# A change to a kernel

A Trainium2 kernel in raw Bass. Each change is traced through the code before it is run; then its result is given, and at the end why.

## The inputs

From the reference program:

~~~python
D_MODEL = 1024
BATCH = 1
SEQ = 2048
DEPTH = 2
DEC_BATCH = 8
DEC_SEQ = 8
PAST_LEN = 16384
PAGE_SIZE = 128
N_EVEN = (DEPTH + 1) // 2
N_ODD = DEPTH // 2
RET_HEADS = 4
RET_DK = 64
RET_DV = 128
RET_CHUNK = 64
RET_ROPE_BASE = 10000.0
RET_Q = RET_HEADS * RET_DK
RET_V = RET_HEADS * RET_DV
RWKV_HEADS = 8
RWKV_N = 64
RWKV_W = RWKV_HEADS * RWKV_N
RWKV_LORA_W = 64
RWKV_LORA_A = 64
RWKV_GN_EPS = 64e-5
SHIFT_W = 3 * RWKV_W + RWKV_LORA_W + RWKV_LORA_A
GDN_HEADS = 8
GDN_DK = 128
GDN_DV = 128
GDN_CONV = 4
GDN_CHUNK = 64
GDN_QK = GDN_HEADS * GDN_DK
GDN_VW = GDN_HEADS * GDN_DV
GDN_QKV = 2 * GDN_QK + GDN_VW
E_IN = 2 * RET_Q + 2 * RET_V + SHIFT_W + RWKV_W
E_MIX = RET_V + RWKV_W
O_IN = GDN_QKV + GDN_VW + 2 * GDN_HEADS
O_MIX = GDN_VW
NORM_EPS = 1e-6
L2_EPS = 1e-12
kernel_name = 'hybrid_retention_rwkv7_gdn_step'
~~~

The reference program's inputs, by name, type and shape:

~~~text
x_prompt: float32 [1, 2048, 1024]
x_sample: float32 [8, 8, 1024]
state_ret: float32 [1, 8, 4, 64, 128]
state_rwkv: float32 [1, 8, 8, 64, 64]
state_shift: float32 [1, 8, 1664]
state_gdn: float32 [1, 8, 8, 128, 128]
state_conv: float32 [1, 8, 3, 3072]
norm_e: float32 [1, 1024]
w_in_e: float32 [1, 1024, 3712]
rwkv_mu: float32 [1, 1664]
rwkv_w0: float32 [1, 512]
rwkv_w2: float32 [1, 64, 512]
rwkv_a0: float32 [1, 512]
rwkv_a2: float32 [1, 64, 512]
rwkv_kk: float32 [1, 512]
rwkv_ka: float32 [1, 512]
rwkv_rk: float32 [1, 8, 64]
rwkv_ln_w: float32 [1, 512]
rwkv_ln_b: float32 [1, 512]
ret_norm_w: float32 [1, 512]
w_out_e: float32 [1, 1024, 1024]
norm_o: float32 [1, 1024]
w_in_o: float32 [1, 1024, 4112]
gdn_conv_w: float32 [1, 4, 3072]
gdn_a_log: float32 [1, 8]
gdn_dt_bias: float32 [1, 8]
gdn_norm_w: float32 [1, 128]
w_out_o: float32 [1, 1024, 1024]
final_norm: float32 [1024]
~~~

## The kernel

This version passes the check below. Parts that the changes do not touch are left out, as marked.

~~~python
import concourse.bass as bass
import numpy as np
from concourse import mybir
from contextlib import ExitStack
F32 = mybir.dt.float32
F32R = mybir.dt.float32r
ALU = mybir.AluOpType
ACT = mybir.ActivationFunctionType
AXX = mybir.AxisListType.X
P = 128
D = 1024
KD = D // P
SEQ, DEC_B, DEC_T = 2048, 8, 8
NS = DEC_B * DEC_T
PT = SEQ // P
# ... lines 16 to 45 left out
def project_phase(nc, name, x, norm_row, w_in, tok_cols, gated, ch_blocks, tok_out, ch_out, taps, mix):
# ... lines 47 to 50 left out
    PARTS = 4
# ... lines 52 to 57 left out
    with ctx:
        def sb(n, shape):
            return ctx.enter_context(nc.sbuf_tensor(f"{name}_{n}", shape, F32))
        def sem(n):
            return new_semaphore(nc, sems, f"{name}_{n}")
# ... lines 63 to 134 left out
        READ, counts = {}, [0, 0]
# ... lines 136 to 301 left out
        def _(dve):
# ... lines 303 to 315 left out
            def split_weights(u, which=slice(0, PARTS)):
                n = units[u][1]
                for i, r, ks in parts(u)[which]:
                    dve.wait_ge(s_wh, r + 1)
                    nc.vector.tensor_tensor(w_lo[u % BUFS][:, ks, 0:n].bitcast(F32R), raw[r % RAW][:, :, 0:n],
                                            w_hi[u % BUFS][:, ks, 0:n], ALU.subtract).then_inc(s_ws, 1)
# ... lines 322 to 427 left out
def bc1(ap, n):
    shape = list(ap.shape)
    return ap.unsqueeze(1).to_broadcast([shape[0], n] + shape[1:])
LEVELS = [1 << j for j in range(7)]
CK = 64
# ... lines 433 to 456 left out
Q = 32
def block_tables():
    t = np.arange(Q)
    eye = np.eye(Q, dtype=np.float32)
    off = [((t[:, None] // (2 * b) == t[None, :] // (2 * b)) & (t[:, None] // b % 2 == 1) & (t[None, :] // b % 2 == 0))
           .astype(np.float32) for b in LEVELS[:5]]
    return np.tile(np.concatenate([off[0].T + eye] + [o + eye for o in off[1:]] + [eye], 1), (P // Q, 1))
# ... lines 464 to 470 stand in the diff
def seq_table():
    t = np.arange(P)
    return np.stack([t // DEC_T == q for q in range(DEC_B)], 1).astype(np.float32)
def rotary_table():
    half = RDK // 2
    step = np.arange(half, dtype=np.float32) * (np.float32(1.0) / np.float32(half - 1))
# ... lines 477 to 484 left out
def mix_even_phase(nc, t_in, out):
    ctx = ExitStack()
    sems = []
    with ctx:
        def sb(n, shape):
            return ctx.enter_context(nc.sbuf_tensor(f"me_{n}", shape, F32))
        def sem(n):
            return new_semaphore(nc, sems, f"me_{n}")
        H = WH
# ... lines 494 to 499 left out
        w_hi = sb("w_hi", [P, KD, D])
        w_lo = sb("w_lo", [P, KD // 2, D])
# ... lines 502 to 508 stand in the diff
        seqs = sb("seqs", [P, DEC_B])
        seq4 = sb("seq4", [P, DEC_B // 2])
# ... lines 511 to 533 left out
        IL = sb("IL", [P, H, CK])
        ILc = sb("ILc", [P, H, Q])
        TA = sb("TA", [P, H, 2, Q])
        XA = sb("XA", [P, H, Q])
        TF = sb("TF", [P, H, CK])
# ... lines 539 to 581 left out
        A_, B_, C_, D_, BX, BY, BC = bk[3], bk[4], bk[2], bk[6], bk[7], bk[1], (bk[0], bk[5])
# ... lines 583 to 586 left out
        s_c = [sem(f"constants{j}_loaded") for j in range(3)]
# ... lines 588 to 592 left out
        s_wl = [sem(f"output_weights{j}_rest_stored") for j in range(KD)]
# ... lines 594 to 598 left out
        s_x = sem("x_loaded")
        s_tab = sem("sample_tables_loaded")
# ... lines 601 to 607 stand in the diff
            "mg0_ready mg1_ready mg_read "
            "diagonals_copied rhs_ready rhs_copied u_ready wv_ready y_ready y_copied delta0_ready delta1_ready fac_ready state_new "
            "centered y_squared stats_ready roots_ready rstd_ready gates_weighted ret_mixed mixed mix_turned mixT_rounded0 mixT_rounded1 mixT_written0 mixT_written1 "
            "h0_ready h_ready h_stored").split()}
        s_px = sem("X_ready")
        s_pxc = sem("X_masked")
        s_pt = sem("T_ready")
        s_ptc = sem("T_written")
        s_pass = sem("waits_passed")
        s_so = sem("states_stored")
        s_smr = [sem(f"sample_ret_state{j}_loaded") for j in range(2)]
        s_smp = sem("sample_wk_state_loaded")
        s_zq = sem("sample_queries_cleared")
# ... lines 621 to 633 left out
        def levels_of(n):
            return [b for b in LEVELS[1:] if b < (DEC_T if n == PT else CK)]
        LV = [sum(len(levels_of(i)) for i in range(n)) for n in range(NT + 1)]
        def level_count(n, b):
            return LV[n] + levels_of(n).index(b) + 1 if b in levels_of(n) else None
        def await_(eng, name, n):
            if n >= 0:
                eng.wait_ge(E[name], n + 1)
        def await_chunk(eng, name, t, c):
            if t >= 0:
                eng.wait_ge(E[name], 2 * t + c + 1)
        def rows_of(c):
            return slice(CK * c, CK * c + CK)
# ... lines 647 to 657 left out
        def _(sp):
            def load_xs(q):
                await_(sp, "factors_turned", q - 2)
                await_(sp, "bonus_in", q - 2)
# ... lines 662 to 668 left out
            def load_constants(j):
                for dst, src in CONSTANTS[j]:
                    sp.dma_start(dst, src).then_inc(s_c[j], 16)
# ... lines 672 to 703 left out
            for p, t, n, m, q in STEPS:
# ... lines 705 to 746 left out
                if t == PT:
                    await_chunk(sp, "state_new", PT - 1, 1)
# ... lines 749 to 758 left out
                if m == PT - 1:
                    await_(sp, "decays_ready", m)
# ... lines 761 to 768 left out
        def _(pool):
            def mul(o, a, b):
                return nc.gpsimd.tensor_tensor(o, a, b, ALU.mult)
            def weigh_gates(t):
# ... lines 773 to 777 left out
                await_(pool, "mixed", t - 1)
# ... lines 779 to 782 left out
                nc.gpsimd.tensor_tensor(bt, bt, rows[:, 2 * W:3 * W], ALU.add)
            def gate_bonus(t):
# ... lines 785 to 792 stand in the diff
            def state_decays(m):
                await_(pool, "exps_ready", m)
                await_chunk(pool, "state_new", m - 3, 1)
# ... lines 796 to 802 left out
                last_op.then_inc(E["fac_ready"], 1)
            def bonus(m):
                await_(pool, "k_ready", m)
                await_(pool, "sums_ready", m - 1)
                mul(z[:], xs[m % 2][:, 0:4, :], kf[:])
                pool.drain()
                mul(z[:], z[:], bc(par[:, 16:20], P)).then_inc(E["bonus_in"], 1)
# ... lines 810 to 817 stand in the diff
                mul(osb[:], osb[:], bc(rstd[:, 8:12], RDV))
                pool.drain()
                await_(pool, "mix_turned", t - 1)
                mul(mix[:, 0:W], flat(osb[:]), g[:, 0:W]).then_inc(E["ret_mixed"], 1)
# ... lines 822 to 828 stand in the diff
                r = [rt[:, k].rearrange("p (h c) -> p h c", h=8) for k in range(4)]
# ... lines 830 to 844 left out
            def ret_by_sequence(h):
                if h == 0:
                    await_chunk(pool, "delta0_ready", PT - 1, 1)
                    await_chunk(pool, "delta1_ready", PT - 1, 1)
# ... lines 849 to 852 left out
                mul(vmr[h], bc1(tv[PT % 2][0:NS, h * RDV:(h + 1) * RDV], 4), bc(seq4[0:NS], RDV)).then_inc(s_mr, 1)
            def values_by_sequence(h):
# ... lines 855 to 859 left out
                mul(val4[h], bc1(tokV[0][0:NS, h, :], 4), bc(seq4[0:NS], WN)).then_inc(s_v4, 1)
# ... lines 861 to 867 stand in the diff
            for j in range(2):
                pool.wait_ge(s_c[j], 16 * N_C[j])
            pool.wait_ge(s_setup, 2)
            for p, t, n, m, q in STEPS:
                if t == 0:
# ... lines 873 to 891 stand in the diff
                    await_(pool, "sums_ready", PT)
                    nc.gpsimd.memset(QST[:], 0.0).then_inc(s_zq, 1)
                    await_(pool, "mixed", t)
# ... lines 895 to 902 left out
        def _(act):
            def A(o, i, f, **kw):
                return nc.scalar.activation(o, i, f, **kw)
            def low_rank_input(q):
                act.wait_ge(s_lin[q % 2], 16 * (q // 2 + 1))
                lin = xs[q % 2][0:64, NSH - 1, :]
                A(lin, lin, ACT.Tanh).then_inc(E["lin_ready"], 1)
            def low_rank(q):
                await_(act, "factors_ready", q - 1)
# ... lines 912 to 916 left out
                last_op.then_inc(E["tanh_ready"], 1)
            def log_decays(m):
                A(th[:, 0], th[:, 0], ACT.Identity, scale=LW_SCALE, bias=fix[:, 16:17]).then_inc(E["lw_ready"], 1)
            def key_factors(m):
                await_(act, "factors_ready", m - 1)
# ... lines 922 to 930 stand in the diff
                else:
# ... lines 932 to 937 left out
                last_op.then_inc(E["exps_ready"], 1)
            def squared_keys(m):
                await_(act, "kk_raw", m)
                await_(act, "sums_ready", m - 1)
                A(sq[:], kkr[:], ACT.Square).then_inc(E["squares_ready"], 1)
# ... lines 943 to 946 left out
            def squared_outputs(t):
                await_(act, "centered", t)
                A(yq[:], yb[:], ACT.Square).then_inc(E["y_squared"], 1)
# ... lines 950 to 953 left out
            def turned_q_k(n):
                await_(act, "qk_turned", n)
                await_(act, "q_scaled", n - 1)
                A(qkT[:], heads(C_, P), ACT.Copy).then_inc(E["qkT_written"], 1)
            def right_side(t, c):
                at = rows_of(c)
                await_chunk(act, "rhs_ready", t, c)
                A(rhs[at], heads(A_, WN)[at], ACT.Copy).then_inc(E["rhs_copied"], 1)
            def outputs_of_values(t):
                await_(act, "y_ready", t)
                await_(act, "mixed", t - 1)
                A(yb[0:CK], heads(C_, WN)[CK:P], ACT.Copy)
                A(yb[CK:P], heads(C_, WN)[0:CK], ACT.Copy).then_inc(E["y_copied"], 1)
            def token_major(m):
                await_(act, "factors_turned", m)
                await_chunk(act, "delta0_ready", m - 2, 1)
                await_chunk(act, "delta1_ready", m - 2, 1)
# ... lines 971 to 974 left out
            def outputs_of_retention(n):
                await_(act, "ret_ready", n)
                await_(act, "ret_mixed", n - 1)
                A(osb[:], heads(A_, RDV), ACT.Copy).then_inc(E["o_copied"], 1)
# ... lines 979 to 990 left out
            def level(n, b):
# ... lines 992 to 997 stand in the diff
                    for p0 in (2 * Q, 0):
                        last_op = A(TF[p0:p0 + Q, :, Q:2 * Q],
                                    BY[p0:p0 + Q, 0:8 * Q].rearrange("p (h c) -> p h c", c=Q), ACT.Copy)
                last_op.then_inc(s_ptc, 1)
# ... lines 1002 to 1010 stand in the diff
                    level(n, 2)
                if n == 0:
                    round_weights(4)
# ... lines 1014 to 1019 stand in the diff
                    level(n, 4)
# ... lines 1021 to 1054 stand in the diff
        @block.vector
        def _(dve):
            def tt(o, a, b, op):
                return nc.vector.tensor_tensor(o, a, b, op)
# ... lines 1059 to 1062 left out
            M, AD, SU = ALU.mult, ALU.add, ALU.subtract
            gam_s = gamma_pow(DEC_T)
            def decays(m):
                await_(dve, "lw_ready", m)
                if m == PT:
                    dve.wait_ge(s_tab, 32)
                await_(dve, "exps_ready", m - 1)
# ... lines 1070 to 1074 left out
                dve.sem_inc(E["decays_ready"], 1)
            def raw_keys(m):
                dve.wait_ge(s_xs[m % 2], 16 * (m // 2 + 1))
# ... lines 1078 to 1084 stand in the diff
            def factors(m):
                KRm, x = KR[m % 2], xs[m % 2]
# ... lines 1087 to 1099 left out
                tt(by_chunk(KRm[:, 1]), by_chunk(x[:, 0:4, :]), ex0[:, :, 1:], M).then_inc(E["factors_ready"], 1)
            def attention(n):
                dec = T("dec", n).rearrange("p (h c) -> p h c", h=RH)
                for k, bank in enumerate((B_, A_)):
                    await_(dve, f"scores{k}_ready", n)
                    last_op = tt(att[:, k:4:2, :], heads(bank, P)[:, 0:2, :], dec[:, k:4:2, :], M)
                last_op.then_inc(E["att_written"], 1)
            def lengths(m):
                await_(dve, "sums_ready", m)
                sums = D_[:, 0:2 * P].rearrange("p (k b r) -> p k b r", k=2, r=Q)
# ... lines 1110 to 1114 left out
            def low_products(m):
                for k, bank in enumerate((C_, D_)):
                    await_(dve, f"keys{k}_ready", m)
                    both = heads(bank, P)
                    tt(IL[:, k:H:2, :], both[:, :, 0:CK], bc(n2[m % 3][:, k:H:2], CK), M)
# ... lines 1120 to 1131 stand in the diff
                nc.vector.transpose(TA[:, :, 0, :], TA[:, :, 1, :]).then_inc(E["first_T"], 1)
            def masked(n):
                for k, bank in enumerate((A_, B_)):
                    await_(dve, f"mg{k}_ready", n)
                    last_op = tt(MG[:, k:H:2].rearrange("p h w c -> p h (w c)"), heads(bank, P),
                                 bc1(tabs["sample" if n == PT else "prompt"][:, 0:2 * CK], 4), M)
                last_op.then_inc(E["mg_read"], 1)
            def mask(n, b):
# ... lines 1140 to 1143 left out
                if b < Q:
                    tt(XA[:], px, bc1(blocks[:, LEVELS.index(b), :], H), M).then_inc(s_pxc, 1)
                else:
                    nc.vector.tensor_copy(XA[:], px).then_inc(s_pxc, 1)
            def turn_blocks(n, b):
                if level_count(n, b) is None:
                    return
                dve.wait_ge(s_ptc, level_count(n, b))
                nc.vector.transpose(TA[:, :, 1, :], TA[:, :, 0, :])
# ... lines 1153 to 1164 stand in the diff
                nc.vector.tensor_copy(KST, BX[:].rearrange("p (b w c) -> p b w c", b=4, w=2)).then_inc(s_ksc, 1)
            def sample_queries():
# ... lines 1167 to 1171 left out
            def solved(t, c):
                at = rows_of(c)
                await_chunk(dve, "u_ready", t, c)
                tt(wv[at], heads(B_, WN)[at], bc(n2[t % 3][at], WN), M).then_inc(E["wv_ready"], 1)
            def new_state(t, c):
                for half in range(2):
                    s = s_wk[64 * half:64 * half + 64, :, half, :]
                    await_chunk(dve, f"delta{half}_ready", t, c)
                    tt(s, s, heads(D_, WN)[64 * half:64 * half + 64, 0:4, :], AD)
                dve.drain()
                await_(dve, "fac_ready", t + c)
                s = s_wk[:].rearrange("p b h v -> p b (h v)")
                tt(s, s, bc(fac[t % 3][:, c], 2 * WN), M).then_inc(E["state_new"], 1)
            def ret_state(n):
                gam = gamma_pow(P)
                for half in range(2):
                    p0 = 64 * half
                    await_(dve, f"ret_delta{half}_ready", n)
# ... lines 1190 to 1193 left out
            def centre(t):
                await_(dve, "y_copied", t)
                nc.vector.tensor_reduce(out=mean, in_=yb[:], op=AD, axis=AXX)
                dve.drain()
                ts(mean, mean, 1.0 / WN, None, M, ALU.bypass)
                dve.drain()
                tt(yb[:], yb[:], bc(mean, WN), SU).then_inc(E["centered"], 1)
# ... lines 1201 to 1207 left out
            def inverse_roots(t):
                await_(dve, "roots_ready", t)
                await_(dve, "ret_mixed", t - 1)
                nc.vector.reciprocal(rstd, root).then_inc(E["rstd_ready"], 1)
                dve.drain()
            def mixed(t):
# ... lines 1214 to 1226 left out
            def split_weights(j):
                dve.wait_ge(s_wh, j + 1)
                to = raw_w[j] if j in STREAMED else piece(w_lo, j)
                tt(to.bitcast(F32R), raw_w[j], piece(w_hi, j), SU).then_inc(s_ws, 1)
            def residual(p, half):
                x = x_sb[:, half * 512:(half + 1) * 512]
                dve.wait_ge(s_x, 16 * (p + 1))
                dve.wait_ge(s_piece, p * KD + 4 * half + 4)
                tt(x, x, BC[half][:], AD).then_inc(E["h_ready" if half else "h0_ready"], 1)
# ... lines 1236 to 1243 left out
            def by_sequence(h):
                await_(dve, "y_ready", PT)
                tt(wv4[h], bc1(wv[0:NS, h, :], 4), bc(seq4[0:NS], WN), M).then_inc(s_m, 1)
            def new_wk_state(b):
                dve.wait_ge(s_mu, 4 * (b + 1))
                for r in range(2):
                    part = srw[b][:, 4 * r:4 * r + 4, :]
                    last_op = tt(part, part, ((A_, B_), (BX, BY))[b % 2][r][:, 0:4 * WN].rearrange("p (q v) -> p q v", q=4), AD)
                last_op.then_inc(s_ma, 1)
            dve.wait_ge(s_c[0], 16 * N_C[0])
            ts(fix[:, 0:12], par[:, 0:12], 0.5, None, M, ALU.bypass)
            ts(fix[:, 12:16], par[:, 8:12], -0.5, 1.0, M, AD).then_inc(s_setup, 1)
            dve.wait_ge(s_setup, 2)
            dve.wait_ge(s_c[1], 16 * N_C[1])
            for p, t, n, m, q in STEPS:
                if m == 1:
                    dve.wait_ge(s_c[2], 16 * N_C[2])
# ... lines 1261 to 1264 left out
                if n is not None:
                    mask(n, 2)
# ... lines 1267 to 1323 stand in the diff
                    for h in range(4, H):
# ... lines 1325 to 1354 stand in the diff
                    new_wk_state(2)
                    new_wk_state(3)
                if p == PT:
                    residual(p, 0)
                    residual(p, 1)
        @block.tensor
        def _(pe):
# ... lines 1362 to 1365 left out
            def keep_clock(count):
                for _ in range(count):
                    mm(BC[0][:, 0:P], ident, ident)
            def from_state(t, c):
                at, over = rows_of(c), rows_of(1 - c)
                await_chunk(pe, "state_new", t - 1 + c, 1 - c)
# ... lines 1372 to 1406 left out
            def solve(t, c):
# ... lines 1408 to 1416 left out
            def state_of_chunk(t, c):
# ... lines 1418 to 1420 left out
                for left, right in ((tokK, tokV[t % 2]), (tokB, wv)):
                    if left is tokB:
                        await_chunk(pe, "wv_ready", t, c)
# ... lines 1424 to 1430 left out
            def outputs_of_solved(t):
                await_chunk(pe, "wv_ready", t, chunks_of(t)[-1])
                for h in range(H):
                    for c in chunks_of(t):
                        at = rows_of(c)
                        last_op = mm(C_[rows_of(1 - c), h * WN:(h + 1) * WN], G2T[at, t % 2, h, :], wv[at, h, :], start=False, stop=h == H - 1)
                last_op.then_inc(E["y_ready"], 1)
            def quarter(k):
                return slice(k * Q, (k + 1) * Q)
            def level_X(n, b):
                if level_count(n, b) is None:
                    return
                if b == LEVELS[1]:
                    await_(pe, "first_T", n)
                    await_(pe, "tanh_ready", min(n + 1, PT))
                pe.wait_ge(s_ptc, level_count(n, b) - 1)
                pe.sem_inc(s_pass, 1)
                for h in range(H):
# ... lines 1449 to 1452 left out
                    else:
                        for k in (0, 2):
                            at, to = quarter(k), quarter(k + 1)
                            last_op = mm(BX[to, h * Q:(h + 1) * Q], IL[at, h, Q:2 * Q], TA[at, h, 0, :])
                last_op.then_inc(s_px, 1)
            def level_T(n, b):
                if level_count(n, b) is None:
                    return
                pe.wait_ge(s_pxc, level_count(n, b))
                pe.sem_inc(s_pass, 1)
                for h in range(H):
                    if b < Q:
                        for k in range(4):
                            at = quarter(k)
                            last_op = mm(BY[at, h * Q:(h + 1) * Q], TA[at, h, 1, :], XA[at, h, :])
                    else:
                        cols = slice(h * Q, (h + 1) * Q)
# ... lines 1470 to 1481 left out
            def key_side(n):
                await_chunk(pe, "rhs_copied", n - 1, 1)
                await_chunk(pe, "wv_ready", n - 1, 1)
# ... lines 1485 to 1488 left out
            def key_scores(m):
                await_(pe, "qkT_written", m - 1)
                await_(pe, "lengths_ready", m)
                with_own_chunk(m, 0, (C_, D_), "keys")
            def turn_q_k(n):
# ... lines 1494 to 1500 left out
            def turn_factors(m):
                await_(pe, "factors_ready", m)
# ... lines 1503 to 1509 left out
            def ret_scores(n):
# ... lines 1511 to 1519 left out
            def sums(m):
# ... lines 1521 to 1527 left out
            def turn_sums(m):
                await_(pe, "sums_copied", m)
                for k in range(2):
                    last_op = turn(D_[:, k * P:(k + 1) * P], head_sums[:, k, :])
                last_op.then_inc(E["sums_ready"], 1)
            def ret_out(n):
# ... lines 1534 to 1559 left out
            def ret_delta(n):
# ... lines 1561 to 1567 left out
            def low_rank(q):
# ... lines 1569 to 1617 left out
            def sample_wk_state(b):
# ... lines 1619 to 1634 left out
            pe.wait_ge(s_c[0], 16 * N_C[0])
            pe.wait_ge(s_setup, 2)
            for p, t, n, m, q in STEPS:
                if m == 0:
                    pe.wait_ge(s_c[1], 16 * N_C[1])
                last_step = p == PT
                def beside(count, *parts):
                    if p is not None and not last_step:
                        for part in parts:
# ... lines 1644 to 1732 stand in the diff
                    for part in range(KD):
                        project(p, part)
# ... lines 1735 to 1742 left out
def mix_odd_phase(nc, t_in, out):
    ctx = ExitStack()
    sems = []
    with ctx:
        def sb(n, shape):
            return ctx.enter_context(nc.sbuf_tensor(f"mo_{n}", shape, F32))
        def sem(n):
            return new_semaphore(nc, sems, f"mo_{n}")
        H = GH
# ... lines 1752 to 1756 left out
        blocks = sb("blocks", [P, 8, Q])
# ... lines 1758 to 1781 left out
        IL = sb("IL", [P, H, P])
        ILc = sb("ILc", [P, H, Q])
        TA = sb("TA", [P, H, 2, Q])
        XA = sb("XA", [P, H, Q])
        TB = sb("TB", [P, H, 2 * Q])
        X64 = sb("X64", [P, H, 2 * Q])
        TF = sb("TF", [P, H, P])
        Wv = sb("Wv", [P, H, GD])
        Wd = sb("Wd", [P, H, GD])
        S = sb("S", [P, H, GD])
# ... lines 1792 to 1826 left out
        s_c = sem("constants_loaded")
# ... lines 1828 to 1840 left out
        E = {n: sem(n) for n in (
            "masked_g sums_subtracted exponents_ready diff_ready decay_exp decays_masked squares_ready sums_read roots_ready "
            "keys_turned keys_squared keys_written queries_turned values_turned values_written values_scaled gates_weighted mixT_rounded ks0_ready ks1_ready rhs0_ready rhs1_ready "
            "qs_ready qs_scaled products0_ready products1_ready products0_read products1_read "
            "first_T diagonals_copied low_written u0_ready u1_ready w_ready o_ready o_summed o_squared stats_ready rms_ready "
            "state_delta_ready state_new mixed mix_turned mixT_written projected0 projected1 h0_ready h_ready h_squared y_ready y_stored").split()}
# ... lines 1847 to 1862 left out
        def levels_of(n):
            return [b for b in LEVELS[1:] if b < (DEC_T if n == PT else P)]
# ... lines 1865 to 1868 left out
        def await_(eng, name, n):
            if name in FROM_SECOND:
                n -= 1
            if n >= 0:
                eng.wait_ge(E[name], n + 1)
# ... lines 1874 to 1878 left out
        def _(sp):
# ... lines 1880 to 1894 left out
            def load(dst, src, s):
                sp.dma_start(dst, src).then_inc(s, 16)
            load(ba[:], t_in["tok_o"][:, D:D + 2 * H].rearrange("(n p) c -> p n c", p=P), s_g)
            load(alog[:], t_in["alog"], s_g)
            load(tabs["prompt"][:], t_in["tab_op"], s_t)
            load(seqs[:], t_in["seqs"], s_t)
            load(tabs["sample"][:], t_in["tab_os"], s_t)
            load_c(0, "keys")
# ... lines 1903 to 1909 stand in the diff
                load_c(1, what)
# ... lines 1911 to 2011 left out
        def _(act):
# ... lines 2013 to 2027 left out
            def scale_queries(t):
# ... lines 2029 to 2043 left out
            def level(n, b):
# ... lines 2045 to 2067 left out
            def decays(m):
# ... lines 2069 to 2077 left out
            def keys(m):
# ... lines 2079 to 2175 left out
        def _(dve):
            def tt(o, a, b, op):
                return nc.vector.tensor_tensor(o, a, b, op)
# ... lines 2179 to 2182 left out
            M, AD, SU = ALU.mult, ALU.add, ALU.subtract
# ... lines 2184 to 2219 left out
            def new_state(t):
# ... lines 2221 to 2227 left out
            def mask(n, b):
# ... lines 2229 to 2238 left out
            def turn_blocks(n, b):
                if level_count(n, b) is None:
                    return
                dve.wait_ge(s_ptc, level_count(n, b))
                nc.vector.transpose(TA[:, :, 1, :], TA[:, :, 0, :])
                dve.drain()
            def diagonals(n):
# ... lines 2246 to 2278 left out
            def mixed(t):
                await_(dve, "gates_weighted", t)
                await_(dve, "mix_turned", t - 1)
                dve.drain()
                tt(mix[:], flat(o1), z[t % 2][:], M).then_inc(E["mixed"], 1)
            def residual(p, q):
                hj = h_sb[p % 2][:, q * 512:(q + 1) * 512]
                dve.wait_ge(s_h[p % 2], 16 * (p // 2 + 1))
                await_(dve, f"projected{q}", p)
                tt(hj, hj, bk[BC[q]][:], AD).then_inc(E["h_ready" if q else "h0_ready"], 1)
# ... lines 2289 to 2361 left out
            def split_weights(k):
                dve.wait_ge(s_wh, k + 1)
                tt(w_lo[:, k, :].bitcast(F32R), raw_w[k], w_hi[:, k, :], SU).then_inc(s_ws, 1)
# ... lines 2365 to 2468 left out
        def _(pe):
# ... lines 2470 to 2473 left out
            def keep_clock(count):
                for _ in range(count):
                    mm(bk[BC[0]][:], ident, tabs["prompt"][:])
# ... lines 2477 to 2509 left out
            def solve(t):
# ... lines 2511 to 2541 left out
            def level_X(n, b):
# ... lines 2543 to 2563 left out
            def level_T(n, b):
# ... lines 2565 to 2600 left out
            def turn_log_decay_sums():
                pe.wait_ge(s_pro, 6)
                sums = cums.rearrange("p n h -> p (n h)")
# ... lines 2604 to 2749 left out
    mix_even_phase(nc, t_in, dict(out, h=t_in["h"]))
# ... lines 2751 to 2758 left out
def host_layout(a):
# ... lines 2760 to 2769 left out
    return dict(
# ... lines 2771 to 2788 left out
        blocks_e=even_block_tables(), ident=np.eye(P, dtype=np.float32), pair=pair_table(), seqs=seq_table(), rot=rotary_table())
# ... lines 2790 to 2798 left out
    t_in = {k[3:]: nc.dram_tensor(k, v.shape, F32, kind="ExternalInput").ap() for k, v in arrays.items()}
# ... lines 2800 to 2817 left out
~~~

## The check

Each version is built for the chip and then run in the instruction-level simulator with its race detector on. The run must end, and the outputs must be finite and agree with the reference within bounds. A version can fail by a data race, a semaphore race, a deadlock, NaN or inf, wrong values, a read of memory that it has not written, or a refusal by the build. The simulator fills memory that was never written with NaN and refuses most reads of bytes that still belong to an earlier tile. The race detector takes semaphore waits and drains, with what follows from them, as order. Queue order serves between TensorE's matmuls and transposes, except in the row-tile case below; on another engine it does not order a compute instruction's write after an earlier compute instruction's read, whatever the distance. It also counts as data races, when nothing orders them, two engines on one PSUM bank and 32-partition quadrant, reads included; two matmuls from different row tiles of one tiling mode into one bank and quadrant; and two Pool instructions in which different Q7 cores both read or both write the same 16 partitions, the cores being counted from each operand's start partition. A wait on an engine's compute instruction covers its earlier compute instructions. Most reads of SBUF or PSUM bytes last written under another tensor's name are refused, padding included.

## Change 1, to the kernel above

~~~diff
--- before.py
+++ after.py
@@ -464,7 +464,8 @@
 def even_block_tables():
     t = np.arange(Q)
     low = [((t[:, None] // seg == t[None, :] // seg) & (t[:, None] < t[None, :])).astype(np.float32) for seg in (P, DEC_T)]
-    return np.concatenate([block_tables()] + [np.tile(m, (P // Q, 1)) for m in low], 1)
+    side = [np.repeat(np.arange(P // Q) % 2 == k, Q)[:, None].astype(np.float32) for k in range(2)]
+    return np.concatenate([block_tables()] + [np.tile(m, (P // Q, 1)) * k for m in low + [np.ones((Q, Q))] for k in side], 1).astype(np.float32)
 def pair_table():
     p = np.arange(P)
     return np.concatenate([np.stack([p < 64, p >= 64], 1), np.zeros((P, 30))], 1).astype(np.float32)
@@ -502,7 +503,7 @@
         ring = [sb(f"ring{j}", [P, 2, W]) for j in range(2)]
         tabs = {"prompt": sb("tab_p", [P, ET_COLS]), "sample": sb("tab_s", [P, D])}
         reset = sb("reset", [P, 4 * P])
-        blocks = sb("blocks", [P, 8, Q])
+        blocks = sb("blocks", [P, 12, Q])
         ident_sb = sb("ident", [P, P])
         ident = ident_sb[:]
         pair = sb("pair", [P, Q])
@@ -601,7 +602,7 @@
         s_xs = [sem(f"channels{j}_loaded") for j in range(2)]
         s_setup = sem("setup_done")
         E = {n: sem(n) for n in (
-            "lin_ready lora0_ready lora1_ready tanh_ready lw_ready decays_ready exps_ready kk_raw squares_ready k_ready bonus_in "
+            "lin_ready lora0_ready lora1_ready tanh_ready lw_ready decays_ready exps_ready key_factors_ready kk_raw squares_ready k_ready bonus_in "
             "factors_ready factors_turned tok_written pair_sums_ready sums_copied sums_ready lengths_ready keys0_ready keys1_ready low_read first_T rt_read "
             "rotated qk_turned qkT_written q_scaled scores0_ready scores1_ready att_written ret_ready o_copied "
             "ret_delta0_ready ret_delta1_ready ret_state_new "
@@ -785,8 +786,6 @@
                 gy = g[:, W:2 * W]
                 bt = flat(Bt[:])
                 pool.drain()
-                if t < PT:
-                    await_chunk(pool, "state_new", t, 0)
                 mul(bt, bt, gy)
                 pool.drain()
                 mul(gy, gy, rows[:, W:2 * W]).then_inc(E["gates_weighted"], 1)
@@ -810,8 +809,6 @@
             def scale_queries(n):
                 await_(pool, "qkT_written", n)
                 await_(pool, "ret_ready", n - 1)
-                if n < PT:
-                    await_(pool, "factors_ready", n + 1)
                 mul(qsT[:], qkT[:, 0:2, :], T("qdec", n).rearrange("p (b c) -> p b c", b=2)).then_inc(E["q_scaled"], 1)
             def mix_retention(t):
                 await_(pool, "rstd_ready", t)
@@ -822,7 +819,6 @@
             def rotate(m):
                 pool.wait_ge(s_qk, 32 * (m + 1))
                 await_(pool, "factors_ready", m)
-                await_(pool, "diagonals_copied", m - 1)
                 await_(pool, "qk_turned", m - 1)
                 qk_in = tqk[:].rearrange("p (h c two) -> p h c two", h=8, two=2)
                 cos, sin = bc1(rot[:, 0:32], 8), bc1(rot[:, 32:64], 8)
@@ -861,7 +857,6 @@
             def new_wk_state(b):
                 pool.wait_ge(s_ma, b + 1)
                 mul(srw[b], srw[b], bc(ex0[:, 2 * b, DEC_T:NS + 1:DEC_T], WN)).then_inc(s_mc, 1)
-            nc.gpsimd.memset(TF[:], 0.0)
             nc.gpsimd.memset(s_ret[:], 0.0)
             nc.gpsimd.memset(s_wk[:], 0.0)
             nc.gpsimd.memset(fix[:, 16:17], LW_SCALE).then_inc(s_setup, 1)
@@ -873,19 +868,17 @@
                     pool.wait_ge(s_rows, 1)
                 if t is not None:
                     weigh_gates(t)
+                    gate_bonus(t)
                 if m is not None:
+                    bonus(m)
                     state_decays(m)
-                    bonus(m)
-                if t is not None:
-                    gate_bonus(t)
-                if n is not None:
-                    scale_queries(n)
-                if m is not None:
                     rotate(m)
                 if t == 0:
                     pool.wait_ge(s_ws, 5)
                 if t is not None:
                     mix_retention(t)
+                if n is not None:
+                    scale_queries(n)
                 if m is not None:
                     scale_keys(m)
                 if t == PT - 1:
@@ -922,9 +915,10 @@
                 await_(act, "bonus_in", m - 1)
                 for b in range(4):
                     last_op = A(kf[:, b, :], th[:, 1, b, :], ACT.Identity, scale=fix[:, 8 + b:9 + b], bias=fix[:, 12 + b:13 + b])
-                return last_op
+                last_op.then_inc(E["key_factors_ready"], 1)
             def exponentials(m):
                 await_(act, "decays_ready", m)
+                await_(act, "fac_ready", m - 1)
                 if m == PT:
                     A(ex0[:, :, 1:], by_chunk(cum[:]), ACT.Exp)
                     last_op = A(ex2[:], cum[:], ACT.Exp, scale=-1.0)
@@ -992,6 +986,8 @@
                 if level_count(n, b) is None:
                     return
                 act.wait_ge(s_pt, level_count(n, b))
+                if b == Q:
+                    await_(act, "diagonals_copied", n)
                 if b < Q:
                     last_op = A(TA[:, :, 0, :], BY[:, 0:8 * Q].rearrange("p (h c) -> p h c", c=Q), ACT.Copy)
                 else:
@@ -1002,9 +998,10 @@
             act.wait_ge(s_setup, 2)
             for p, t, n, m, q in STEPS:
                 act.drain()
+                if q is not None:
+                    low_rank_input(q)
                 if m is not None:
                     log_decays(m)
-                    key_factors(m)
                 if t is not None:
                     right_side(t, 0)
                 if n is not None:
@@ -1014,6 +1011,8 @@
                     round_weights(5)
                 if m is not None:
                     exponentials(m)
+                    squared_keys(m)
+                    key_factors(m)
                 if t is not None and t < PT:
                     right_side(t, 1)
                 if n is not None:
@@ -1021,34 +1020,30 @@
                 if n == 0:
                     round_weights(6)
                     round_weights(7)
+                if n is not None:
+                    level(n, 8)
                 if t is not None:
+                    outputs_of_values(t)
                     squared_retention(t)
-                    outputs_of_values(t)
-                if n is not None:
-                    level(n, 8)
+                    squared_outputs(t)
                 if m is not None:
-                    squared_keys(m)
-                if q is not None:
-                    low_rank_input(q)
-                if n is not None:
-                    turned_q_k(n)
+                    token_major(m)
+                if n is not None:
                     level(n, 16)
                 if m is not None:
-                    token_major(m)
-                if t is not None:
-                    squared_outputs(t)
-                if n is not None:
-                    level(n, 32)
-                if m is not None:
                     copy_sums(m)
+                if n is not None:
+                    turned_q_k(n)
                 if t is not None:
                     roots(t)
                 if n is not None:
-                    outputs_of_retention(n)
+                    level(n, 32)
                 if q is not None:
                     low_rank(q)
                 if t is not None:
                     turned_mix(t)
+                if n is not None:
+                    outputs_of_retention(n)
                 if m == 0:
                     for j in range(4):
                         round_weights(j)
@@ -1078,7 +1073,7 @@
                 await_(dve, "squares_ready", m - 1)
                 tt(kkr[:], xs[m % 2][:, 4:8, :], bc(par[:, 12:16], P), M).then_inc(E["kk_raw"], 1)
             def keys(m):
-                await_(dve, "exps_ready", m)
+                await_(dve, "key_factors_ready", m)
                 dve.drain()
                 tt(kf[:], kf[:], xs[m % 2][:, 4:8, :], M).then_inc(E["k_ready"], 1)
                 stt(th[:, 1], th[:, 1], 1.0, kkr[:], AD, M)
@@ -1120,12 +1115,13 @@
                     last_op = tt(G2T[:, m % 2, k:H:2, :], both[:, :, CK:P], bc1(T("incl", m), 4), M)
                 last_op.then_inc(E["low_read"], 1)
                 dve.drain()
-                mask = blocks[:, 7 if m == PT else 6, :]
-                for k in range(4):
-                    at = slice(k * Q, (k + 1) * Q)
-                    tt(ILc[at], IL[at, :, k % 2 * Q:k % 2 * Q + Q], bc1(mask[at], H), M)
-                dve.drain()
-                tt(ILc[:], ILc[:], bc1(blocks[:, 5, :], H), AD)
+                j = 8 if m == PT else 6
+                tt(XA[:], IL[:, :, Q:2 * Q], bc1(blocks[:, j + 1, :], H), M)
+                tt(ILc[:], IL[:, :, 0:Q], bc1(blocks[:, j, :], H), M)
+                dve.drain()
+                tt(XA[:], XA[:], bc1(blocks[:, 5, :], H), AD)
+                dve.drain()
+                tt(ILc[:], ILc[:], XA[:], AD)
                 dve.drain()
                 tt(TA[:, :, 1, :], ILc[:], bc1(blocks[:, 0, :], H), M)
                 dve.drain()
@@ -1153,12 +1149,8 @@
                 dve.drain()
             def diagonals(n):
                 await_chunk(dve, "u_ready", n - 1, 1)
-                if n == PT:
-                    nc.vector.memset(TF[:], 0.0)
-                    dve.drain()
-                for k in range(4):
-                    at = slice(k * Q, (k + 1) * Q)
-                    last_op = nc.vector.tensor_copy(TF[at, :, k % 2 * Q:k % 2 * Q + Q], TA[at, :, 1, :])
+                for k in range(2):
+                    last_op = tt(TF[:, :, k * Q:k * Q + Q], TA[:, :, 1, :], bc1(blocks[:, 10 + k, :], H), M)
                 last_op.then_inc(E["diagonals_copied"], 1)
             def sample_state_products():
                 dve.wait_ge(s_ks, 1)
@@ -1267,57 +1259,51 @@
                 if n == 0:
                     split_weights(2)
                 if m is not None:
-                    raw_keys(m)
+                    decays(m)
                 if t == 0:
                     dve.wait_ge(s_wl[7], 16)
                 if t is not None:
                     solved(t, 0)
                 if m is not None:
-                    decays(m)
-                if n is not None:
-                    turn_blocks(n, 2)
+                    raw_keys(m)
                 if n == 0:
                     split_weights(3)
                 if t is not None and t < PT:
                     new_state(t, 0)
                 if n is not None:
+                    turn_blocks(n, 2)
                     mask(n, 4)
-                if m is not None:
-                    keys(m)
                 if n == 0:
                     split_weights(4)
                     split_weights(5)
-                if n is not None:
-                    turn_blocks(n, 4)
+                if m is not None:
+                    keys(m)
                 if t is not None and t < PT:
                     solved(t, 1)
+                if n is not None:
+                    turn_blocks(n, 4)
+                    mask(n, 8)
+                if n == 0:
+                    split_weights(6)
+                    split_weights(7)
+                if m == 1:
+                    dve.wait_ge(s_wl[3], 16)
+                if m is not None:
+                    factors(m)
+                if t is not None and t < PT:
+                    new_state(t, 1)
+                if n is not None:
+                    masked(n)
+                if t is not None:
+                    centre(t)
                 if t == PT:
-                    centre(t)
                     for h in range(4):
                         by_sequence(h)
                     new_ret_state(0)
                     new_ret_state(1)
-                if n == 0:
-                    split_weights(6)
-                    split_weights(7)
-                if n is not None:
-                    mask(n, 8)
-                    masked(n)
+                if n is not None:
+                    mask(n, 16)
                     turn_blocks(n, 8)
-                    mask(n, 16)
-                if t is not None and t < PT:
-                    new_state(t, 1)
-                if m == 1:
-                    dve.wait_ge(s_wl[3], 16)
-                if m is not None:
-                    factors(m)
-                if n is not None:
-                    turn_blocks(n, 16)
-                    mask(n, 32)
-                if t is not None and t < PT:
-                    centre(t)
-                if n is not None:
-                    diagonals(n)
                 if t is not None:
                     norm_stats(t)
                 if t == PT:
@@ -1325,30 +1311,33 @@
                         by_sequence(h)
                     new_ret_state(2)
                     new_ret_state(3)
-                if p is not None and p < PT:
-                    residual(p, 0)
+                if n is not None:
+                    turn_blocks(n, 16)
+                    mask(n, 32)
                 if m is not None:
                     lengths(m)
-                if t is not None:
-                    inverse_roots(t)
-                if n is not None:
-                    attention(n)
-                if t is not None:
-                    mixed(t)
-                if t == PT:
-                    new_wk_state(0)
-                    new_wk_state(1)
+                if n is not None:
+                    diagonals(n)
                 if m is not None:
                     low_products(m)
                 if m == 0:
                     split_weights(0)
                     split_weights(1)
+                if t is not None:
+                    inverse_roots(t)
+                    mixed(t)
+                if t == PT:
+                    new_wk_state(0)
+                    new_wk_state(1)
+                if n is not None:
+                    attention(n)
                 if n == PT:
                     sample_queries()
+                if p is not None and p < PT:
+                    residual(p, 0)
+                    residual(p, 1)
                 if t is not None:
                     split_mix(t)
-                if p is not None and p < PT:
-                    residual(p, 1)
                 if n is not None and n < PT:
                     ret_state(n)
                 if t == PT:
@@ -1644,89 +1633,83 @@
                             project(p, part)
                     elif p is None and n is not None:
                         keep_clock(count)
+                if n is not None:
+                    level_X(n, 2)
                 if t is not None:
                     values_part(t)
                     from_state(t, 0)
                 if n == 0:
-                    keep_clock(8)
-                if n is not None:
-                    level_X(n, 2)
-                beside(4, 0)
+                    keep_clock(12)
+                if n is not None:
+                    level_T(n, 2)
+                if t is not None:
+                    solve(t, 0)
                 if n == 0:
                     keep_clock(12)
-                if t is not None:
-                    solve(t, 0)
-                if n is not None:
-                    level_T(n, 2)
-                beside(4, 1)
-                if t == PT:
-                    outputs_of_solved(t)
-                elif t is not None:
+                if n is not None:
+                    level_X(n, 4)
+                if t is not None and t < PT:
                     state_of_chunk(t, 0)
-                if n is not None:
-                    level_X(n, 4)
-                beside(6, 2)
+                beside(6, 0)
                 if t is not None and t < PT:
                     from_state(t, 1)
-                if n == 0:
-                    keep_clock(8)
                 if n is not None:
                     level_T(n, 4)
-                beside(4, 3)
                 if t is not None and t < PT:
                     solve(t, 1)
+                if n == 0:
+                    keep_clock(12)
+                if n is not None:
+                    level_X(n, 8)
+                    key_side(n)
+                if t is not None and t < PT:
+                    state_of_chunk(t, 1)
+                if n is not None:
+                    level_T(n, 8)
+                if t is not None:
+                    outputs_of_solved(t)
+                if n is not None:
+                    level_X(n, 16)
+                beside(8, 1, 2)
                 if t == PT:
                     for r in range(2):
                         sample_ret_state(1, r)
-                if n is not None:
-                    level_X(n, 8)
-                beside(4, 4)
-                if t is not None and t < PT:
-                    outputs_of_solved(t)
-                    state_of_chunk(t, 1)
-                if n is not None:
-                    key_side(n)
-                    level_T(n, 8)
-                beside(4, 5)
-                if t == PT:
-                    sample_wk_state(0)
-                if n is not None:
-                    level_X(n, 16)
-                    turn_q_k(n)
-                    if n == 0:
-                        keep_clock(8)
-                    level_T(n, 16)
-                beside(4, 6)
-                if t == PT:
-                    sample_wk_state(1)
                 if m == 0:
                     keep_clock(24)
                 if m is not None:
                     turn_factors(m)
+                beside(4, 3)
+                if t == PT:
+                    sample_wk_state(0)
+                if n is not None:
+                    level_T(n, 16)
+                    turn_q_k(n)
+                if m is not None:
+                    sums(m)
                 if n is not None:
                     level_X(n, 32)
-                beside(4, 7)
+                if m is not None:
+                    turn_sums(m)
+                if n is not None:
+                    level_T(n, 32)
+                if m is not None:
+                    key_scores(m)
+                beside(8, 4, 5)
+                if t == PT:
+                    sample_wk_state(1)
+                if n is not None:
+                    ret_scores(n)
+                if q is not None:
+                    low_rank(q)
+                beside(8, 6, 7)
                 if t == PT:
                     sample_wk_state(2)
-                if m == 0:
-                    keep_clock(5)
-                if n is not None:
-                    level_T(n, 32)
-                if m is not None:
-                    sums(m)
-                    turn_sums(m)
-                if n is not None:
-                    ret_scores(n)
-                if m is not None:
-                    key_scores(m)
-                if n is not None:
-                    ret_out(n)
-                if q is not None:
-                    low_rank(q)
-                if n is not None and n < PT:
-                    ret_delta(n)
                 if t is not None:
                     turn_mix(t)
+                if n is not None:
+                    ret_out(n)
+                    if n < PT:
+                        ret_delta(n)
                 if t == PT:
                     sample_wk_state(3)
                 if last_step:
@@ -1903,7 +1886,7 @@
             load(ident, t_in["ident"], s_id)
             load_c(0, "queries")
             load_c(0, "values")
-            load(blocks[:], t_in["blocks_e"].rearrange("p (n c) -> p n c", c=Q), s_c)
+            load(blocks[:], t_in["blocks_e"][:, 0:8 * Q].rearrange("p (n c) -> p n c", c=Q), s_c)
             load(gw[:], t_in["gw"], s_c)
             load(fin[:], t_in["fin"], s_c)
             for what in ("keys", "queries", "values"):
~~~

### Trace

1. The diff in order.
 - `even_block_tables`: the two low masks become six side-selected tables, at indices 6 to 11. `blocks` grows from 8 to 12 tables.
 - New semaphore `key_factors_ready`.
 - Pool: loses the waits on `state_new` in `gate_bonus`, `factors_ready` in `scale_queries` and `diagonals_copied` in `rotate`, and the first memset of `TF`. Its step is reordered.
 - ACT: `key_factors` increments its own semaphore, `exponentials` waits on `fac_ready`, `level` at b = 32 waits on `diagonals_copied`. Its step is reordered.
 - DVE: `keys` waits on `key_factors_ready`. `low_products` uses `XA` as scratch. `diagonals` writes all of `TF`. Its step is reordered.
 - PE: the step is reordered over `A_`, `B_`, `C_`, `D_`, `BX`, `BY`.
 - The odd phase loads `blocks_e[:, 0:8 * Q]`.

2. Tables. `block_tables()` gives 5 + 1 = 6 tables, 192 columns. The list `low + [ones]` has three members with two sides each, so 6 more and 384 columns in all. Index 6 + k is the prompt mask, 8 + k the sample mask, 10 + k plain ones. Side k = 0 covers partitions 0–31 and 64–95; side 1 covers the others. `np.ones` is float64, but the final `.astype(np.float32)` restores the type. The growth is 4·32·4 = 512 bytes per partition. In the odd phase tables 0 to 5 are unchanged and 6 and 7 now hold different content; its uses of them are left out.

3. `low_products`. Does the side selection reproduce the old diagonal? For quarters 0 and 2, column block 0 times mask 6 survives and the other term is zero plus `eye`. For quarters 1 and 3, column block Q:2Q survives. The sum of both plus `eye` equals the old `ILc`. `XA` was last read by `level_T(n, 32)`. `low_products(m)` waits for `keys0_ready` and `keys1_ready`, which `key_scores(m)` raises, and the PE order now has `level_T(n, 32)` before `key_scores(m)`. That wait covers PE's earlier reads of `XA`, and also its reads of `IL` and `TA`. Drains separate the write of `XA`, its add and its use. Closed.

4. `TF`. The memsets are gone; are any bytes left unwritten? `diagonals(n)` runs k = 0, 1 over all 128 partitions and columns 0:32 and 32:64, which is all of `CK` = 64. The blocks off the diagonal become zero. `level(n, 32)` then writes rows 0–31 and 64–95, columns 32:64, which now overlap with `diagonals`. The line `await_(act, "diagonals_copied", n)` orders the two. At n = PT no level 32 exists and `diagonals` alone writes zeros there. The old readers finished under `u_ready` of n − 1, chunk 1. Closed.

5. Could the new wait in `level(n, 32)` deadlock? `diagonals(n)` follows `mask(n, 32)` and `lengths(m)` on DVE. `lengths` needs `sums_ready`, from `turn_sums(m)`, which needs `sums_copied`. ACT issues `copy_sums(m)` before `level(n, 32)`, and PE issues `sums` and `turn_sums` before `level_T(n, 32)`. No cycle there. `exponentials(m)` waiting on `fac_ready` of m − 1 refers to the previous step. `keys(m)` needs `key_factors(m)`, whose printed waits are on m − 1. Closed on the printed lines.

6. The DVE level sequence is the next place. The new order of calls for one n is: `mask(n, 2)`, `turn_blocks(n, 2)`, `mask(n, 4)`, `turn_blocks(n, 4)`, `mask(n, 8)`, then `mask(n, 16)`, `turn_blocks(n, 8)`, then `turn_blocks(n, 16)`, `mask(n, 32)`. The pair for 16 and 8 is swapped against the others; the removed lines had `turn_blocks(n, 8)` ahead of `mask(n, 16)`. Does anything need the turn before the mask?

7. The consumer is `level_T(n, 16)`. It runs `pe.wait_ge(s_pxc, level_count(n, b))` and then `mm(BY[at, ...], TA[at, h, 1, :], XA[at, h, :])`. So it reads `TA[:, :, 1, :]`. The only writer of those bytes for this level is `nc.vector.transpose(TA[:, :, 1, :], TA[:, :, 0, :])` in `turn_blocks(n, 8)`, which ends in `dve.drain()` and raises no semaphore. Its visibility to PE therefore rested on a later DVE increment, the `s_pxc` of the following mask.

8. Values for n = 0. `levels_of(0)` is 2, 4, 8, 16, 32, so the counts are 1 to 5. `mask(0, 8)` makes `s_pxc` 3. `level_T(0, 8)` raises `s_pt` to 3, ACT copies `BY` into `TA[:, :, 0, :]` and raises `s_ptc` to 3. `level_X(0, 16)` needs `s_ptc` ≥ 4 − 1 = 3, which holds, and raises `s_px`. `mask(0, 16)` ends in `.then_inc(s_pxc, 1)`, giving 4. From that increment `level_T(0, 16)` may pass, while DVE is only then issuing the transpose of `turn_blocks(0, 8)`. Both touch all four quarters of `TA[:, :, 1, :]`. At n = 7 the counts are larger by 35, and the same pair is open.

9. Might another PE wait between `level_X(n, 16)` and `level_T(n, 16)` cover the transpose? PE does `beside(8, 1, 2)`, `turn_factors(m)`, `beside(4, 3)`. `turn_factors` waits for `factors_ready`, which DVE raises before `masked(n)` and so before the swapped pair. Its further lines are left out, as are those of `project`, which works on the earlier row tile p. The next DVE increments after the transpose belong to `norm_stats(t)` and `mask(n, 32)`. The latter needs `level_X(n, 32)`, which PE issues after `level_T(n, 16)`. At n = 0 there is no t, so the first DVE increment after the transpose is the `s_pxc` of `mask(0, 32)`, too late. No printed wait orders the two.

10. Does the swapped pair stall instead? `mask(n, 16)` needs `level_X(n, 16)`, which needs only `s_ptc` from ACT and reads slot 0. No turn is required, so DVE proceeds and no deadlock hides the race. The Trainium skill's overview says that the engines run in parallel and synchronize only through semaphores, so DVE program order gives PE nothing here. If PE runs first it also uses the factors turned after level 4, which would give wrong numbers besides.

11. Remaining places. `turn_blocks(n, 16)` before `mask(n, 32)` keeps the proper order. `key_scores(m)` writes `C_` and `D_` after `qkT_written` of m − 1 and `lengths_ready` of m, which frees both banks. The removed Pool waits name no buffer of their functions in the printed lines; some of those bodies are left out. No further finding.

12. Weighing. The tables, `TF`, `XA` and the added waits hold. The unordered transpose in `turn_blocks(n, 8)` against the matmul reads of `level_T(n, 16)` is open on every schedule and for every prompt tile from n = 0. Wrong values would be a consequence of it. The forecast is that the race detector reports a data race on `TA[:, :, 1, :]` between VectorE and TensorE.

Verdict before the run: it fails with a data race (chance of passing: 4 in 100).

### Result

The version failed with a data race.

~~~text
RaceCondition: Single-core race (core 0)
READ(me_TA) without proper synchronization with prior op WRITE(me_TA) which is DVE instruction #424, but this READ is only synchronized with DVE instructions through #423.
Prior Instruction I-10567 : DVE StreamTranspose wait:S[me_T_written]>=3 out=[dt.float32@me_TA_set+32:[[512, 128], [64, 8], [1, 32]]] in=[dt.float32@me_TA_set:[[512, 128], [64, 8], [1, 32]]] 
Current Instruction I-13194 :  PE Matmult out=[dt.float32@me_b1_set:[[512, 32], [1, 32]]] in=[dt.float32@me_XA_set:[[256, 32], [1, 32]], dt.float32@me_TA_set+32:[[512, 32], [1, 32]]] start_tensor_calc=True stop_tensor_calc=True tile_size=(32, 32) tile_position=(0, 0) 
~~~

## Trying a fix

Steps 6 to 9 found this fault. The message's transpose, waiting on `T_written` >= 3, is `turn_blocks(0, 8)`, DVE instruction #424. The matmul into bank 1 is `level_T(0, 16)`, synchronized only through #423. The turn must precede the increment of `mask(n, 16)`.

~~~diff
--- before.py
+++ after.py
@@ -1303,6 +1303,6 @@
                     new_ret_state(1)
                 if n is not None:
+                    turn_blocks(n, 8)
                     mask(n, 16)
-                    turn_blocks(n, 8)
                 if t is not None:
                     norm_stats(t)
~~~

With the turn first, its drain ends before the mask raises `s_pxc` to 4, so `level_T(0, 16)` waits for the transpose; later tiles follow alike. The turn needs `s_ptc` 3 from ACT's `level(n, 8)`, which does not depend on `mask(n, 16)`, so no cycle appears. The other turn and mask pairs already stand in this order. No count or space changes. The main risk is a second fault in the reordered step, resting on left-out waits, that this race hid. Chance of passing: 88 in 100.

The patched version gave wrong values.

~~~text
output 0 (1, 2048, 1024): relative error 1.823e-01 (under 2e-2 is asked for); farthest at (0, 123, 770): -11.480369567871094 for 27.451356887817383
output 1 (8, 8, 1024): relative error 6.393e-02 (under 2e-2 is asked for); farthest at (6, 7, 288): 4.533973693847656 for 15.455448150634766
output 2 (1, 1, 4, 64, 128): relative error 4.092e-06 (under 2e-2 is asked for); farthest at (0, 0, 3, 60, 42): -23.374670028686523 for -23.374765396118164
output 3 (1, 1, 8, 64, 64): relative error 5.857e-06 (under 2e-2 is asked for); farthest at (0, 0, 0, 27, 49): -4.337175369262695 for -4.337252616882324
output 4 (1, 1, 1664): relative error 5.592e-07 (under 2e-2 is asked for); farthest at (0, 0, 858): 1.8118960857391357 for 1.8118984699249268
output 5 (1, 1, 8, 128, 128): relative error 3.704e-01 (under 2e-2 is asked for); farthest at (0, 0, 1, 36, 87): 2.4613163471221924 for 0.972481369972229
[cut]
~~~

### A second try, on top of the first

The race is gone, and a fault that it hid now shows. Outputs 2 and 3, the even phase's final states, agree within 6e-6, while output 5, shaped like the odd phase's state, is off by 3.704e-01. The odd phase still loads eight tables from `blocks_e`. Before the change, 6 and 7 were the prompt and sample masks on every quarter; change 1 made both the prompt mask, 6 zero on quarters 1 and 3, 7 zero on 0 and 2. Likely the left-out odd code still picks 6 or 7 as masks. Both must be whole again. Separate sides at 8 and 9 supply that with 10 tables and no new DMA, so the odd phase's left-out `s_c` counts stand. The even phase multiplies by side, sums, then masks.

~~~diff
--- before.py
+++ after.py
@@ -466,5 +466,5 @@
     low = [((t[:, None] // seg == t[None, :] // seg) & (t[:, None] < t[None, :])).astype(np.float32) for seg in (P, DEC_T)]
     side = [np.repeat(np.arange(P // Q) % 2 == k, Q)[:, None].astype(np.float32) for k in range(2)]
-    return np.concatenate([block_tables()] + [np.tile(m, (P // Q, 1)) * k for m in low + [np.ones((Q, Q))] for k in side], 1).astype(np.float32)
+    return np.concatenate([block_tables()] + [np.tile(m, (P // Q, 1)) for m in low] + [np.repeat(k, Q, 1) for k in side], 1).astype(np.float32)
 def pair_table():
     p = np.arange(P)
@@ -504,5 +504,5 @@
         tabs = {"prompt": sb("tab_p", [P, ET_COLS]), "sample": sb("tab_s", [P, D])}
         reset = sb("reset", [P, 4 * P])
-        blocks = sb("blocks", [P, 12, Q])
+        blocks = sb("blocks", [P, 10, Q])
         ident_sb = sb("ident", [P, P])
         ident = ident_sb[:]
@@ -1116,11 +1116,12 @@
                 last_op.then_inc(E["low_read"], 1)
                 dve.drain()
-                j = 8 if m == PT else 6
-                tt(XA[:], IL[:, :, Q:2 * Q], bc1(blocks[:, j + 1, :], H), M)
-                tt(ILc[:], IL[:, :, 0:Q], bc1(blocks[:, j, :], H), M)
-                dve.drain()
-                tt(XA[:], XA[:], bc1(blocks[:, 5, :], H), AD)
+                tt(XA[:], IL[:, :, Q:2 * Q], bc1(blocks[:, 9, :], H), M)
+                tt(ILc[:], IL[:, :, 0:Q], bc1(blocks[:, 8, :], H), M)
                 dve.drain()
                 tt(ILc[:], ILc[:], XA[:], AD)
+                dve.drain()
+                tt(ILc[:], ILc[:], bc1(blocks[:, 7 if m == PT else 6, :], H), M)
+                dve.drain()
+                tt(ILc[:], ILc[:], bc1(blocks[:, 5, :], H), AD)
                 dve.drain()
                 tt(TA[:, :, 1, :], ILc[:], bc1(blocks[:, 0, :], H), M)
@@ -1151,5 +1152,5 @@
                 await_chunk(dve, "u_ready", n - 1, 1)
                 for k in range(2):
-                    last_op = tt(TF[:, :, k * Q:k * Q + Q], TA[:, :, 1, :], bc1(blocks[:, 10 + k, :], H), M)
+                    last_op = tt(TF[:, :, k * Q:k * Q + Q], TA[:, :, 1, :], bc1(blocks[:, 8 + k, :], H), M)
                 last_op.then_inc(E["diagonals_copied"], 1)
             def sample_state_products():
~~~

The odd phase again reads its former tables 0 to 7, so its masks select the right entries in all quarters. The even phase computes the same diagonal, `(IL0 * side0 + IL1 * side1) * mask + eye`, with drains between dependent steps. Its table shrinks by 256 bytes per partition. The left-out even load likely takes its width from the array, as it did when 8 became 12. A wrong value in the even outputs, not ruled out by outputs 2 and 3, is the remaining risk. Chance of passing: 88 in 100.

The patched version passed the check.

The pass confirms that the wrong values came from the tables, as try 2 guessed for left-out odd code. It was not run on a chip. Both patches cure: the turn is published by the mask's increment, and tables 6 and 7 are whole masks again. Given up are `mask(n, 16)` ahead of the turn and the combined mask and side tables, so `low_products` has one more multiply and drain. The printed lines show no other place to mend.

## Why change 1 failed

The race is decided by the check's rule: a wait on an engine's compute instruction covers it and its earlier compute instructions, not a later one. Before the change, `turn_blocks(n, 8)` came ahead of `mask(n, 16)`, so the mask's increment of `s_pxc` covered the turn, which increments nothing itself.

The Trainium skill's big-picture page says that engines run in parallel and synchronize only through semaphores. A chip could therefore multiply by stale factors; not run on one.

The second fault follows another rule: a table that two phases load must hold, at each index that a phase reads, the content which that phase's code expects. No semaphore guards that, and the race detector has nothing to report, so only the comparison with the reference showed it. Before the change, indices 6 and 7 held whole masks for both phases.

The trace in hindsight. The forecast of a data race was right, and by the true cause: steps 6 to 9 found the swapped pair, the count of 4 and the missing increment.

Step 12 was false for the tables where it says "The tables, `TF`, `XA` and the added waits hold", and had no support for it: step 2 had left the odd phase's use of tables 6 and 7 open. The second run showed wrong values once the race was gone, and the patched version, with whole masks back at 6 and 7, passed. In the failing version table 7 was the prompt mask on side 1, no longer the sample mask. The odd lines that use table 6 remain left out.

Among the points that rested on left-out lines are that `level_X(n, 16)` reads slot 0 (step 10), and that n = 0 has no t (step 9).

To carry over. When calls on one engine are reordered, check for each write without its own increment which later increment used to publish it, and whether the reader's wait still names an increment issued after that write. When a shared table is laid out anew, check every phase that loads it, index by index.
